# A change to a kernel

A Trainium2 kernel in raw Bass. Each change is traced through the code before it is run; then its result is given, and at the end why.

## The inputs

From the reference program:

~~~python
D_MODEL = 1024
BATCH = 1
SEQ = 1024
DEPTH = 1
DEC_BATCH = 8
DEC_SEQ = 8
PAST_LEN = 4096
PAGE_SIZE = 128
HEAD_DIM = 64
W_A = D_MODEL // 2
W_B = D_MODEL // 4
W_C = D_MODEL // 4
W_MIX = W_A + W_B + W_C
H_A = W_A // HEAD_DIM
KV_A = 2
REP_A = H_A // KV_A
Q_COLS = H_A * HEAD_DIM
KV_COLS = KV_A * HEAD_DIM
L_CMP = 32
SEL_BLOCK = 64
TOP_K = 16
N_LOCAL_FORCED = 2
FORCE_SCORE = 1.0e4
WINDOW = 512
WIN_QBLK = 128
SEL_QBLK = 64
CONV_B = 31
GN_GROUPS = 4
CONV_C = 4
LRU_BLOCKS = 4
LRU_BW = W_C // LRU_BLOCKS
LRU_C = 8.0
NUM_BUCKETS = 32
MAX_DISTANCE = 128
SM_SCALE = HEAD_DIM ** -0.5
EPS = 1e-6
NEG = -1e30
_SIZES = (Q_COLS, KV_COLS, KV_COLS, KV_COLS, KV_COLS, KV_COLS, KV_COLS, 3 * H_A, W_A, 2 * W_B, W_B, W_C, W_C)
D_IN = Q_COLS + 6 * KV_COLS + 3 * H_A + W_A + 3 * W_B + 2 * W_C
kernel_name = 'hymba_nsa_conformer_rglru_step'
~~~

The reference program's inputs, by name, type and shape:

~~~text
x_prompt: float32 [1, 1024, 1024]
x_sample: float32 [8, 8, 1024]
cache_cmp_k: float32 [1, 320, 128, 2, 64]
cache_cmp_v: float32 [1, 320, 128, 2, 64]
cache_sel_k: float32 [1, 320, 128, 2, 64]
cache_sel_v: float32 [1, 320, 128, 2, 64]
cache_win_k: float32 [1, 8, 512, 2, 64]
cache_win_v: float32 [1, 8, 512, 2, 64]
state_conv_b: float32 [1, 8, 30, 256]
state_conv_c: float32 [1, 8, 3, 256]
state_rglru: float32 [1, 8, 256]
page_table: int32 [8, 32]
rel_bias: float32 [32, 8]
g_pre: float32 [1, 1024]
g_post: float32 [1, 1024]
w_in: float32 [1, 1024, 3096]
w_out: float32 [1, 1024, 1024]
w_cmp_k: float32 [1, 32, 64]
w_cmp_v: float32 [1, 32, 64]
conv_b_w: float32 [1, 31, 256]
conv_b_b: float32 [1, 256]
gn_gain: float32 [1, 256]
gn_bias: float32 [1, 256]
w_pw_b: float32 [1, 256, 256]
conv_c_w: float32 [1, 4, 256]
conv_c_b: float32 [1, 256]
w_lru_a: float32 [1, 4, 64, 64]
b_lru_a: float32 [1, 256]
w_lru_x: float32 [1, 4, 64, 64]
b_lru_x: float32 [1, 256]
lru_lambda: float32 [1, 256]
~~~

## The kernel

This version passes the check below. Parts that the changes do not touch are left out, as marked.

~~~python
from contextlib import ExitStack
import numpy as np
import concourse.bass as bass
from concourse import mybir
F32 = mybir.dt.float32
I32 = mybir.dt.int32
ALU = mybir.AluOpType
ACT = mybir.ActivationFunctionType
X = mybir.AxisListType.X
P = 128
D = 1024
T = 1024
NB = 8
DS = 8
S = NB * DS
TOK = T + S
NT = T // P
KD = D // P
HD = 64
G = 2
R = 4
# ... lines 22 to 29 left out
NCB = PAST // L_CMP
# ... lines 31 to 127 left out
def program(nc, dram, outs, scratch):
    with ExitStack() as ctx:
# ... lines 130 to 142 left out
        FREE = at["proj"] + 6 * TOK
# ... lines 144 to 161 left out
        ident = c_("ident")
# ... lines 163 to 179 left out
        late = sb("late", [P, 1536])
# ... lines 181 to 191 left out
        PS = ctx.enter_context(nc.psum_tensor("PS", [P, 8 * 512], F32))
        def bank(b, n=1):
            return PS[:, 512 * b:512 * (b + n)]
# ... lines 195 to 216 left out
        SEM = {}
# ... lines 218 to 242 left out
        def act_strip(act):
            act.wait_ge(startup_evac, 4)
            act.dma_start(scratch["strip"], strip[0:H, :].rearrange("h (o c) -> h o c", o=1).to_broadcast([H, P, SKEW])).then_inc(strip_out, 16)
# ... lines 246 to 273 left out
        def pool_compress(pool):
            pool.wait_ge(rows_ready, 1)
            pool.wait_ge(ld_x[8], 16)
            for n in range(2 * NB):
                src = dram["cmp_k"] if n < NB else dram["cmp_v"]
                if n == NB:
                    pool.wait_ge(k_compressed, 1)
                    pool.dma_start(wcmp, dram["w_cmp_v"].to_broadcast([P, L_CMP * HD])).then_inc(ld_wcmp_v, 16)
# ... lines 282 to 286 left out
        def act_startup(act):
# ... lines 288 to 291 left out
            def loads():
                for u in range(4):
                    act.dma_start(rel[u * BUCKETS:(u + 1) * BUCKETS, 0:H], dram["rel_bias"]).then_inc(ld_rel, 16)
                act.dma_start(rel[:, H:2 * H], dram["rel_bias"][BUCKETS - 1:BUCKETS, :].to_broadcast([P, H])).then_inc(ld_rel, 16)
# ... lines 296 to 300 left out
                act.dma_start(wcmp, dram["w_cmp_k"].to_broadcast([P, L_CMP * HD])).then_inc(ld_wcmp, 16)
                act.dma_start(cwb[:, :], dram["w_small"]).then_inc(ld_wbc, 16)
                act.dma_start(w_gate[:, :, :], dram["w_gate"]).then_inc(ld_wc, 16)
            for n in range(9):
# ... lines 305 to 307 left out
                act.activation(late[0:rows, 0:D], xn[0:rows, n, :], ACT.Square, accum_out=ssq[0:rows, n:n + 1]).then_inc(sq_done, 1)
                act.wait_ge(sq_done, n + 1)
                act.activation(rstd[0:rows, n:n + 1], ssq[0:rows, n:n + 1], ACT.Sqrt, scale=1.0 / D, bias=eps[0:rows, :]).then_inc(rms, 1)
                if n == 4:
                    loads()
        def act_tables(act):
# ... lines 314 to 319 left out
            act.activation(strip[0:H, :], b[0:H, 0:SKEW], ACT.Copy, scale=-1.0).then_inc(startup_evac, 1)
# ... lines 321 to 363 left out
        def act_softplus(act):
# ... lines 365 to 367 left out
            act.activation(spl[:, 2:4], spl[:, 0:2], ACT.Exp, scale=-1.0).then_inc(a_done, 1)
# ... lines 369 to 371 left out
        def act_gates(act, k0, k1):
            for k, (c, t0, n) in enumerate(CC + CC):
                if k0 <= k < k1:
# ... lines 375 to 377 left out
                    bias = p_("b_a" if k < 6 else "b_x", c)
                    act.activation(dst, mail_bank(m)[:, 0:n], ACT.Sigmoid, bias=bias).then_inc(taken[m % 2], 1)
# ... lines 380 to 382 left out
        def act_decay(act, step):
            for c in range(2):
                if step == 0:
                    act.wait_ge(scan_in, c + 1)
                    act.activation(i_gate[c], r_gate(c), ACT.Tanh, scale=spl[:, 10 + c:11 + c]).then_inc(a_done, 1)
                    act.drain()
                    act.activation(r_gate(c), r_gate(c), ACT.Exp, scale=spl[:, 12 + c:13 + c]).then_inc(a_done, 1)
# ... lines 390 to 400 left out
        def act_swish(act):
            for c in range(2):
                act.wait_ge(norm_done, 6 + 3 * (c + 1))
                act.activation(conv[c], conv[c], ACT.Silu, scale=p_("gn_gain", c), bias=p_("gn_bias", c)).then_inc(silu_n, 1)
# ... lines 405 to 448 left out
        def dve_startup(dve):
            def scale(n):
# ... lines 451 to 504 left out
        def dve_xc(dve):
            for s in range(2):
                dve.wait_ge(proj_sb[s], PORDER.index(2) + 1)
# ... lines 508 to 615 left out
        def pe_tables(pe):
# ... lines 617 to 630 left out
            for c in range(2):
                for a in range(2):
                    last = pe.transpose(b[:, 240 * c + 120 * a:240 * c + 120 * (a + 1)],
                                        states[0:120, 256 * a + c * P:256 * a + (c + 1) * P], ident[0:120, 0:120])
# ... lines 635 to 644 left out
        def pe_startup(pe):
            pe.wait_ge(ld_cst, 16)
            def turn(n, h):
                pe.wait_ge(x_scaled, n + 1)
                rows = P if n < NT else S
# ... lines 650 to 652 left out
                for k in range(4):
                    kk = 4 * h + k
                    last = pe.transpose(bank(6 + m % 2)[:, k * P:k * P + rows], xn[0:rows, n, kk * P:(kk + 1) * P], ident[0:rows, 0:rows])
                last.then_inc(x_turned, 1)
            def chunk(s, j, between):
                t0, n = CHUNKS[j]
                for k in range(KD):
# ... lines 660 to 663 left out
                    last = pe.matmul(bank(3 * s + j)[:, 0:n], ring[:, s, k * P:(k + 1) * P], xT[:, k, t0:t0 + n], start=(k == 0), stop=(k == KD - 1))
# ... lines 665 to 677 left out
        def pe_project(pe, n, q0=0, q1=6):
            for q in range(q0, q1):
# ... lines 680 to 684 left out
                for k in range(KD):
                    last = pe.matmul(bank(3 * s + j)[:, 0:w], ring[:, s, k * P:(k + 1) * P],
# ... lines 687 to 689 left out
        def pe_states_c(pe):
            for s in range(2):
                pe.wait_ge(proj_sb[s], PORDER.index(2) + 1)
            b = mail_bank(M_STC)
            bank_free(pe, M_STC)
            for c in range(2):
                x = proj[:, XC + c, :]
                pe.transpose(b[0:3, c * P:(c + 1) * P], x[:, T - 3:T], ident)
                last = pe.transpose(b[0:S, 256 + c * P:256 + (c + 1) * P], x[:, T:], ident)
            post(pe, M_STC, last)
        def pe_states_b(pe):
# ... lines 701 to 703 left out
            for c in range(2):
                pe.transpose(b[0:CB_W - 1, c * P:(c + 1) * P], uu[c][:, T - CB_W + 1:T], ident)
                last = pe.transpose(b[0:S, 256 + c * P:256 + (c + 1) * P], uu[c][:, T:], ident)
            post(pe, M_STB, last)
        def pe_gates(pe, k0, k1):
            if k0 == 0:
                pe.wait_ge(ld_wbc, 16)
                pe.wait_ge(uc_done, 1)
            for k, (c, t0, n) in list(enumerate(CC + CC))[k0:k1]:
# ... lines 713 to 715 left out
        def pe_mean(pe, k0, k1):
            pe.wait_ge(conv_done, 2)
            for k, (c, t0, n) in list(enumerate(CC))[k0:k1]:
# ... lines 719 to 721 left out
        def pe_var(pe, k0, k1):
            for k, (c, t0, n) in list(enumerate(CC))[k0:k1]:
# ... lines 724 to 735 left out
        def pe_last_states(pe):
# ... lines 737 to 739 left out
            for c in range(2):
                last = pe.transpose(mail_bank(m)[0:1 + NB, c * P:(c + 1) * P], i_gate[c][:, T - 1::DS], ident)
            post(pe, m, last)
        def pe_branch_gates(pe):
            pe.wait_ge(ld_wc, 16)
            pe.wait_ge(pads_done, 2)
            for j, (t0, n) in enumerate(CHUNKS):
# ... lines 747 to 753 left out
        def pe_turn_gates(pe):
            bank_free(pe, M_GT)
            pe.wait_ge(gates_sb, 3)
            for n in range(NT + 1):
                w = P if n < NT else S
                last = pe.matmul(mail_bank(M_GT)[0:w, n * 3 * H:(n + 1) * 3 * H], gates_t[:, n * P:n * P + w], c_("fold"), start=True, stop=True)
            post(pe, M_GT, last)
        def carve(a, n):
            return MAIN[:, a:a + n]
        X0 = at["xT"]
        NAT = [VS, VW, KC, VC, KS, KW]
        nat = carve(X0, 6 * 9 * P).rearrange("p (s n c) -> p s n c", s=6, n=9)
        oraw = carve(X0 + 2 * 9 * P, 2 * 4 * 512).rearrange("p (b c n) -> p b c n", b=2, c=4)
        a1 = X0 + 6 * 9 * P
        ptc = carve(a1, NT * G * P).rearrange("p (i g q) -> p i g q", i=NT, g=G)
        prob = carve(a1 + 2048, 4 * 512).rearrange("p (b g n) -> p b g n", b=2, g=G)
        probt = carve(a1 + 4096, 4 * 512).rearrange("p (b g n) -> p b g n", b=2, g=G)
        vb = carve(a1 + 6144, R * P).rearrange("p (r c) -> p r c", r=R)
        oo = carve(a1 + 6656, 2 * R * P).rearrange("p (b n) -> p b n", b=2)
        peaks_p = carve(a1 + 7680, 64).rearrange("p (b u) -> p b u", b=2)
# ... lines 774 to 780 stand in the diff
        vd = carve(X0, 2 * PAST).rearrange("p (b n) -> p b n", b=2)
        selectors = carve(at["proj"] + 2 * TOK, 4 * 3 * P)
        NEW = PAST
        NEW_W = PAST + 3 * DS
        SN = PAST + 4 * DS + WIN
        sd = carve(X0 + 8192, SN)
        a2 = X0 + 8192 + SN
        ptd2 = carve(a2, 2 * 512).rearrange("p (b n) -> p b n", b=2)
        assert a2 + 1024 <= FREE
# ... lines 790 to 792 left out
        kct = late[:, 0:NB * P]
        scd = late[:, NB * P:NB * P + 4 * P].rearrange("p (a n) -> p a n", a=4)
# ... lines 795 to 802 left out
        halves = carve(a1 + 8016, 256)
        pair4 = halves.rearrange("p (a n) -> p a n", a=4)
        kcn_flat = kcn[:, :, :].rearrange("p b c -> p (b c)")
        qbd = kcn_flat[:, 0:NB * Q].rearrange("p (b q) -> p b q", b=NB)
        vnt = kcn_flat[:, NB * Q:NB * Q + NB * 2 * DS]
        mask2 = kcn_flat[:, 640:768]
        osb, osb1 = kcn_flat[:, 768:896], kcn_flat[:, 896:960]
        gd = sb("gd", [P, 4, 3])
        sm = sb("sm", [P, 48])
        sms = [sm[:, :], proj_flat[:, (QT + 3) * TOK:(QT + 3) * TOK + 48]]
# ... lines 813 to 819 stand in the diff
            assert n not in SEM
            SEM[n] = sem(n)
        nat_sb = [sem("nat_act"), sem("nat_dve")]
        kw_ld, vw_ld, dp_sb, dv = [[sem(f"{n}{b}") for b in range(2)] for n in "kw_ld vw_ld dp_sb dv".split()]
        kd_ld, vd_ld = [[sem(f"{n}{b}") for b in range(4)] for n in "kd_ld vd_ld".split()]
        ld_wo = [sem("ld_wo0"), sem("ld_wo1")]
        xo_ld, y_st = [sem(f"xo_ld{b}") for b in range(3)], [sem(f"y_st{b}") for b in range(3)]
        def wait_projections(eng, i=NPROJ // 2):
            for s in range(2):
                eng.wait_ge(proj_sb[s], i)
        def pe_natural(pe):
            wait_projections(pe)
            for n in range(9):
                w = P if n < NT else S
# ... lines 834 to 836 left out
                for s, c in enumerate(NAT):
                    last = pe.transpose(b[0:w, s * P:(s + 1) * P], proj[:, c, n * P:n * P + w], ident)
                last.then_inc(SEM["nat_ps"], 1)
        NAT_DVE = [5, 7]
        def natural(eng, copy, mine):
            for j, n in enumerate(mine):
                w = P if n < NT else S
# ... lines 844 to 846 left out
        def nat_bank(n):
            return bank(2 * (n % 3), 2)
# ... lines 849 to 858 left out
        def sp_natural(sp):
            for k, key in enumerate(("win_k", "win_v")):
                sp.dma_start(outs[11 + 2 * k][0, :, 0:WIN - DS].rearrange("b w g d -> b w (g d)"), dram[key][:, DS:, :]).then_inc(out_done, 16)
            wait_natural(sp)
            for s, o in ((2, 2), (3, 4), (4, 6), (0, 8)):
                sp.dma_start(outs[o][0, 0].rearrange("(n p) g d -> p n (g d)", p=P), nat[:, s, 0:NT, :]).then_inc(SEM["nat_out"], 16)
                sp.dma_start(outs[o + 1][0].rearrange("b t g d -> (b t) (g d)"), nat[0:S, s, 8, :]).then_inc(SEM["nat_out"], 16)
            for s, o in ((5, 10), (1, 12)):
                sp.dma_start(outs[o][0, 0].rearrange("(n p) g d -> p n (g d)", p=P), nat[:, s, NT - WIN // P:NT, :]).then_inc(SEM["nat_out"], 16)
                sp.dma_start(outs[o + 1][0, :, WIN - DS:].rearrange("b t g d -> b t (g d)"), nat[0:S, s, 8, :]).then_inc(SEM["nat_out"], 16)
        def dve_prompt_blocks(dve):
            wait_projections(dve, 8)
            q = proj[:, QT:QT + R, :]
            dve.tensor_scalar(q[:, :, 0:T], q[:, :, 0:T], -HD ** -0.5, None, ALU.mult)
            dve.tensor_scalar(q[:, :, T:], q[:, :, T:], HD ** -0.5, None, ALU.mult)
            dve.memset(kcb, 0.0)
            for k, (c, w) in enumerate(((KC, "wk"), (VC, "wv"))):
                wb = p_(w, 0, L_CMP).rearrange("p (o j) -> p o j", o=1).to_broadcast([P, T // L_CMP, L_CMP])
# ... lines 877 to 880 left out
                dve.tensor_reduce(kcs[:, k, :], prod, X, ALU.add)
            dve.drain()
            for g in range(G):
                dve.tensor_scalar(kcb[g * HD:(g + 1) * HD, g * 32:(g + 1) * 32], kcs[g * HD:(g + 1) * HD, 0, :], -1.0, None, ALU.mult)
            dve.tensor_copy(vc4.rearrange("p (r n) -> p r n", r=R), kcs[:, 1:2, :].to_broadcast([P, R, 32]))
            dve.drain().then_inc(SEM["kc_ready"], 1)
        def pe_prompt_blocks(pe):
            pe.wait_ge(SEM["kc_ready"], 1)
            bank_free(pe, M_VC)
            post(pe, M_VC, pe.transpose(mail_bank(M_VC)[:, 0:P], vc4, ident))
        def pe_prompt_scores(pe, m):
            bank_free(pe, m)
            s = mail_bank(m).rearrange("p (i r n) -> p i r n", i=2, r=R)
            for j in range(2):
                i = 2 * (m - M_PC) + j
                for r in range(R):
# ... lines 897 to 901 left out
        def dve_prompt_scores(dve, m):
            o = sc.rearrange("p (i g r n) -> p i g r n", i=NT, r=R, g=G)
            posted(dve, m)
            for j in range(2):
                i = 2 * (m - M_PC) + j
                s = mail_bank(m)[:, j * 256:(j + 1) * 256].rearrange("p (r g n) -> p g r n", r=R, g=G)
                b = cbias[:, :, 28 - 4 * i:60 - 4 * i].rearrange("p (g r) n -> p g r n", g=G)
                last = dve.tensor_tensor(o[:, i], s, b, ALU.add)
            last.then_inc(taken[m % 2], 1)
        def dve_prompt_cmp(dve):
            dve.wait_ge(taken[(M_PC + 3) % 2], (M_PC + 3) // 2 + 1)
            rows = sc.rearrange("p (h n) -> p h n", n=32)
            spread = lambda x: x.rearrange("p (h o) -> p h o", o=1).to_broadcast([P, 64, 32])
            dve.drain()
            dve.tensor_reduce(mc, rows, X, ALU.max)
# ... lines 917 to 920 left out
        def dve_prompt_norm(dve):
            rows = sc.rearrange("p (h n) -> p h n", n=32)
            spread = lambda x: x.rearrange("p (h o) -> p h o", o=1).to_broadcast([P, 64, 32])
            dve.wait_ge(SEM["cmp_exp"], 1)
            dve.tensor_reduce(lc, rows, X, ALU.add)
# ... lines 926 to 934 left out
        def act_prompt_exp(act):
            act.wait_ge(SEM["cmp_max"], 1)
            act.activation(sc, sc, ACT.Exp).then_inc(SEM["cmp_exp"], 1)
        def pe_prompt_turn(pe):
            pe.wait_ge(SEM["cmp_p"], 1)
            wait_natural(pe)
            for k in range(2 * NT):
                last = pe.transpose(bank(0, 4)[:, k * P:(k + 1) * P], sc[:, k * P:(k + 1) * P], ident)
            last.then_inc(SEM["cmp_pt_ps"], 1)
        def act_prompt_turn(act):
            act.wait_ge(SEM["cmp_pt_ps"], 1)
            flat = ptc.rearrange("p i g q -> p (i g q)")
            for h in range(2):
                act.activation(flat[:, h * T:(h + 1) * T], bank(2 * h, 2), ACT.Copy)
# ... lines 949 to 954 left out
        def pe_decode_keys(pe):
            pe.wait_ge(k_compressed, 1)
            for m in range(M_KT, M_KT + 2):
                bank_free(pe, m)
                for b in range(4):
                    last = pe.transpose(mail_bank(m)[:, b * P:(b + 1) * P], kcn[:, 4 * (m - M_KT) + b, :], ident)
# ... lines 961 to 968 left out
        def dve_decode_queries(dve):
# ... lines 970 to 972 left out
            for g in range(G):
                rows = slice(g * HD, (g + 1) * HD)
                for r in range(R):
                    dve.tensor_copy(qbd[rows].rearrange("p b (g t r) -> p b g t r", g=G, r=R)[:, :, g, :, r],
                                    proj[rows, QT + r, T:].rearrange("p (b t) -> p b t", b=NB))
            dve.drain().then_inc(SEM["qbd_ready"], 1)
        def dve_new_values(dve):
            wait_projections(dve, 10)
            for k, c in enumerate((VS, VW)):
# ... lines 982 to 1001 left out
        def dve_decode_scores(dve):
            posted(dve, M_TG)
            hm = c_("head").rearrange("p (o h) -> p o h", o=1).to_broadcast([P, 12, H])
            dve.tensor_tensor(gtmp[:, :, :], mail_bank(M_TG)[:, 0:96].rearrange("p (a h) -> p a h", h=H), hm, ALU.mult).then_inc(taken[M_TG % 2], 1)
            dve.wait_ge(taken[M_TG % 2], M_TG // 2 + 1)
            dve.tensor_reduce(gd[:, :, :].rearrange("p a b -> p (a b)"), gtmp[:, :, :], X, ALU.add)
            posted(dve, M_DC)
            spread = lambda x: x.rearrange("p (a o) -> p a o", o=1).to_broadcast([P, 4, P])
            bias = dec_bias[:, 0:NCB].rearrange("p (o n) -> p o n", o=1).to_broadcast([P, 4, P])
            dve.tensor_tensor(scd, mail_bank(M_DC).rearrange("p (a n) -> p a n", a=4), bias, ALU.add).then_inc(taken[M_DC % 2], 1)
            dve.wait_ge(taken[M_DC % 2], M_DC // 2 + 1)
            dve.tensor_reduce(sm[:, 0:4], scd, X, ALU.max)
            dve.drain()
            dve.tensor_tensor(scd, scd, spread(sm[:, 0:4]), ALU.subtract).then_inc(SEM["dc_sub"], 1)
        def dve_decode_norm(dve):
            spread = lambda x: x.rearrange("p (a o) -> p a o", o=1).to_broadcast([P, 4, P])
            dve.wait_ge(SEM["dc_exp"], 1)
            dve.tensor_reduce(sm[:, 4:8], scd, X, ALU.add)
# ... lines 1020 to 1028 left out
        def act_decode_exp(act):
            act.wait_ge(SEM["dc_sub"], 1)
            act.activation(scd, scd, ACT.Exp).then_inc(SEM["dc_exp"], 1)
        def pe_importance(pe):
# ... lines 1033 to 1039 left out
            for pr in range(4):
                last = pe.transpose(mail_bank(M_DPT)[:, pr * P:(pr + 1) * P], scd[:, pr, :], ident)
# ... lines 1042 to 1058 left out
        def pe_masks(pe):
# ... lines 1060 to 1065 left out
            for h in range(2):
                m = M_VN + h
                bank_free(pe, m)
                for b in range(4):
                    last = pe.transpose(mail_bank(m)[0:2 * DS, b * P:(b + 1) * P], vnt[:, (4 * h + b) * 2 * DS:(4 * h + b + 1) * 2 * DS], ident)
                post(pe, m, last)
        def act_masks(act):
            posted(act, M_MASK)
            act.activation(halves, mail_bank(M_MASK)[:, 0:4 * NBLK], ACT.Copy).then_inc(taken[M_MASK % 2], 1)
            for h in range(2):
                posted(act, M_VN + h)
# ... lines 1077 to 1090 stand in the diff
                heads = 1 if nk_ == 3 else 4 // nk_
                for r0 in range(0, R, heads):
                    STEPS.append((i, c, br, k0, nk_, kind, r0, heads))
                PARTS.append((i, c, first, len(STEPS)))
            TILE_STEPS[i] = (first_step, len(STEPS))
            TILE_PARTS[i] = len(parts)
# ... lines 1097 to 1102 stand in the diff
        SECOND = set()
        while n < len(PARTS):
            i, c, a, b = PARTS[n]
            if b - a == 1 and n + 1 < len(PARTS) and PARTS[n + 1][3] - PARTS[n + 1][2] == 1:
                BATCH.append([a, a + 1])
                SECOND.add(n + 1)
                n += 2
            else:
                BATCH += [list(range(k, min(k + 2, b))) for k in range(a, b, 2)]
                n += 1
        B_OF = {k: b for b, ks in enumerate(BATCH) for k in ks}
        PART_OF = {k: n for n, p in enumerate(PARTS) for k in range(p[2], p[3])}
        def batch(b):
            return BATCH[b] if 0 <= b < len(BATCH) else []
        ROUND = [("s", k) for k in BATCH[0]]
        for b in range(len(BATCH)):
            ROUND += [("t", k) for k in BATCH[b]] + [("s", k) for k in batch(b + 1)]
        PLACE = {x: n for n, x in enumerate(ROUND)}
        def score_set(k, g):
            return bank(2 * (PLACE["s", k] % 3) + g)
        def turn_set(k, g):
            return bank(2 * (PLACE["t", k] % 3) + g)
        def values_bank(n):
            return bank(7 if n in SECOND else 6)
        def done_batch(i):
            return B_OF[TILE_STEPS[i][1] - 1]
        SLOTS = [(b, j) for b in range(1, len(BATCH) + 1) for j in range(len(BATCH[b - 1]))
                 if not any(PART_OF[k] in SECOND for k in BATCH[b - 1])]
        TAIL = len(BATCH) + 1
        SLOTS += [(TAIL, j) for j in range(2 * R)]
        SIDE, at_slot = [], 0
        for i in ORDER:
            for c in [None] + [PARTS[n][1] for n in range(FIRST_PART[i], LAST_PART[i] + 1)]:
                while SLOTS[at_slot][0] < done_batch(i) + (c is not None):
                    at_slot += 1
                SIDE.append((SLOTS[at_slot], i, "cmp" if c is None else "weight", c))
                at_slot += 1
        LAST_SIDE = {i: max(m for m, x in enumerate(SIDE) if x[1] == i) for i in ORDER}
        def dve_pairs_prepare(dve):
# ... lines 1142 to 1146 left out
            for r in range(R):
                dve.tensor_copy(vb[32 * r:32 * r + 32, r, :], vct[32 * r:32 * r + 32, :])
            dve.drain().then_inc(SEM["vb_ready"], 1)
        def act_pairs(act):
            def evac(k):
                for g in range(G):
                    n = width(k)
                    act.wait_ge(SEM["t_ps"], 2 * k + g + 1)
                    if k >= 2:
                        act.wait_ge(SEM["pv_ps"], k - 1)
# ... lines 1157 to 1168 stand in the diff
                act.activation(gap, gap, ACT.Exp).then_inc(SEM["stat_exp"], 1)
            for b, ks in enumerate(BATCH):
                for k in ks:
                    exp(k)
                for i in range(NT - 1, 3, -1):
                    if done_batch(i) == b:
                        join(i)
                for k in ks:
                    evac(k)
        def dve_pairs(dve):
            def peak(k):
                i, c, br, k0, nk_, kind, r0, heads = STEPS[k]
                n = width(k)
                dve.wait_ge(SEM["s_ps"], k + 1)
# ... lines 1183 to 1189 stand in the diff
                            v = s.rearrange("p (a n) -> p a n", a=2)
                            dve.tensor_tensor_reduce(v, v, diag[:, 0:h + 1:h, :], 1.0, BIG, ALU.add, ALU.min, m).then_inc(SEM["s_max"], 1)
                        else:
                            dve.tensor_tensor(s[:, n - 2 * P:], s[:, n - 2 * P:], diag[:, h, :], ALU.add)
                            dve.drain()
                            dve.tensor_reduce(m, s, X, ALU.min).then_inc(SEM["s_max"], 1)
                    else:
                        v = s.rearrange("p (h n) -> p h n", h=heads)
                        if kind == "near":
                            dve.tensor_tensor(v, v, diag[:, h:h + heads, 2 * P - nk_ * P:], ALU.add)
                            dve.drain()
                        if kind == "edge":
# ... lines 1202 to 1217 stand in the diff
            def gaps(i):
                pk, gp, w, top = views(i)
                dve.tensor_tensor(top, pk[:, :, 0, :], pk[:, :, 1, :], ALU.min)
                dve.drain()
                for f in range(2):
# ... lines 1223 to 1234 stand in the diff
                    dve.tensor_tensor(top, w[:, :, 0, :], w[:, :, 1, :], ALU.add)
                    dve.drain()
                    dve.reciprocal(lsum, lsum)
                    dve.drain()
                    dve.tensor_tensor(by_head, by_head, gate, ALU.mult)
                    dve.drain()
                    for f in range(2):
                        last = dve.tensor_tensor(w[:, :, f, :], gp[:, :, f, :], top, ALU.mult)
# ... lines 1243 to 1284 stand in the diff
            for m, (at_, i, kind, c) in enumerate(SIDE):
                if kind == "weight":
# ... lines 1287 to 1298 stand in the diff
                pe.wait_ge(SEM["side_sb"], m)
            behind = [n for n in SECOND if B_OF[PARTS[n][2]] + 1 < at_[0]]
            if behind:
                pe.wait_ge(SEM["o_sb2"], max(behind) + 1)
            if kind == "cmp":
                for r in range(R):
                    for g in range(G):
                        last = pe.matmul(bank(7)[g * HD:(g + 1) * HD, r * P:(r + 1) * P], vb[:, r, g * HD:(g + 1) * HD], ptc[:, i, g, :], start=True, stop=True)
            else:
                pe.wait_ge(SEM["w_ready"], ORDER.index(i) + 1)
# ... lines 1309 to 1315 stand in the diff
            for h in range(2):
                pe.wait_ge(taken[(M_VN + h) % 2], (M_VN + h) // 2 + 1)
            pe.wait_ge(SEM["vb_ready"], 1)
            def place_free(kind, k):
                n = PLACE[kind, k] - 3
                if n >= 0:
                    before, m = ROUND[n]
                    pe.wait_ge(SEM["p_sb"] if before == "s" else SEM["t_sb"], 2 * m + 2)
            def scores(k):
                i, c, br, k0, nk_, kind, r0, heads = STEPS[k]
                place_free("s", k)
                for h in range(heads):
                    for g in range(G):
                        rows = slice(g * HD, (g + 1) * HD)
                        last = pe.matmul(score_set(k, g)[:, h * nk_ * P:(h + 1) * nk_ * P], proj[rows, QT + r0 + h, i * P:(i + 1) * P],
                                         proj[rows, (KS, KW)[br], k0 * P:(k0 + nk_) * P], start=True, stop=True)
                last.then_inc(SEM["s_ps"], 1)
            def turn(k):
                for g in range(G):
                    pe.wait_ge(SEM["p_sb"], 2 * k + g + 1)
                    if g == 0:
                        place_free("t", k)
                    for e in range(width(k) // P):
                        last = pe.transpose(turn_set(k, g)[:, e * P:(e + 1) * P], prob[:, k % 2, g, e * P:(e + 1) * P], ident)
                    last.then_inc(SEM["t_ps"], 1)
            def values(k):
                i, c, br, k0, nk_, kind, r0, heads = STEPS[k]
                n = PART_OF[k]
                if k == PARTS[n][2]:
                    if n in SECOND:
                        pe.wait_ge(SEM["side_sb"], sum(x[0][0] <= B_OF[k] for x in SIDE))
                    else:
                        free = max((m for m in range(n) if m not in SECOND), default=-1)
                        pe.wait_ge(SEM["o_sb2"], free + 1) if free >= 0 else None
                for g in range(G):
                    pe.wait_ge(SEM["t_sb"], 2 * k + g + 1)
                for e in range(nk_):
                    for g in range(G):
                        p = probt[:, k % 2, g, 0:width(k)].rearrange("p (h e q) -> p h e q", h=heads, e=nk_)[:, :, e, :]
                        o = values_bank(n)[g * HD:(g + 1) * HD, r0 * P:(r0 + heads) * P].rearrange("p (h q) -> p h q", h=heads)
                        last = pe.matmul(o, nat[:, br, k0 + e, g * HD:(g + 1) * HD], p, start=(e == 0), stop=(e == nk_ - 1))
                last.then_inc(SEM["pv_ps"], 1)
            for k in BATCH[0]:
                scores(k)
            for b in range(TAIL + 1):
                for j, k in enumerate(batch(b - 1)):
                    values(k)
                    for m, item in enumerate(SIDE):
                        if item[0] == (b, j):
                            pe_side(pe, m)
                for k in batch(b):
                    turn(k)
                if b == len(BATCH) - 1:
                    pe_decode_keys_turn(pe, 0, 0)
                for k in batch(b + 1):
                    scores(k)
        TAIL_SIDES = [m for m, item in enumerate(SIDE) if item[0][0] == TAIL]
        NC = PAST // 512
        ROUNDS = 5
        QUARTERS = [(b2, g, 32 * (2 * b2 + g)) for b2 in range(2) for g in range(G)]
# ... lines 1376 to 1384 left out
        def keys_bank(b2):
            return bank(KEYS + b2)
        def turned_bank(c):
            return bank(TURNED + c % 2)
        def scores_bank(r, c):
            return bank(SCORED + k_no(r, c) % 2)
        def gather(p):
            o = bank(6 + p % 2)
            return o[:, 0:HD], o[:, HD:2 * HD], o[:, 2 * HD:3 * HD], o[:, 3 * HD:3 * HD + P], o[:, 3 * HD + P:3 * HD + P + 2 * DS]
# ... lines 1394 to 1402 left out
        def pool_values(pool, pr, h):
            for b2 in range(2):
                pool.indirect_dma_start(vd[:, b2, h * 2048:(h + 1) * 2048], None, half_rows("sel_v"),
                                        bass.IndirectOffsetOnAxis(row8[:, 2 * pr + b2, h:h + 1], 0)).then_inc(vd_ld[2 * h + b2], 16)
        def pool_first_keys(pool):
            pool.wait_ge(taken[M_MASK % 2], M_MASK // 2 + 1)
            pool.wait_ge(SEM["cmp_pt_ps"], 1)
            pool.wait_ge(so_out, 16 * N_SO)
            pool.wait_ge(k_compressed, 2)
            for h in range(2):
                pool_keys(pool, 0, h)
# ... lines 1414 to 1421 stand in the diff
                        pool.wait_ge(SEM["kused"], 2 * rnd + h + 1)
# ... lines 1423 to 1429 stand in the diff
                    sp.dma_start(dst[:, b2, :], dram[src][2 * pr + b2].rearrange("(p j) c -> p (j c)", p=P)).then_inc(ld[b2], 16)
            sp.wait_ge(SEM["s_max"], 2 * NS)
            window(0, "win_k", kw_d, kw_ld)
            window(0, "win_v", vw_d, vw_ld)
            for rnd in range(4):
                if rnd < 3:
                    sp.wait_ge(SEM["wkused"], rnd + 1)
                    window(rnd + 1, "win_k", kw_d, kw_ld)
                if rnd == 3:
# ... lines 1439 to 1442 left out
                if rnd >= 1:
                    sp.wait_ge(SEM["wvused"], rnd)
                    window(rnd, "win_v", vw_d, vw_ld)
# ... lines 1446 to 1453 left out
        def act_decode(act):
            def keys(r, c):
# ... lines 1456 to 1458 left out
                act.activation(ktc[:, k_no(r, c) % 2].rearrange("p b n -> p (b n)"), bank(KEYS, 2), ACT.Copy).then_inc(SEM["kt_sb"], 1)
            def exp(p, n):
# ... lines 1461 to 1466 left out
                act.activation(sd[:, a:b], sd[:, a:b], ACT.Exp, bias=sm[:, 40:41] if n < 5 else sm[:, 41:42],
                               accum_out=sm[:, 28 + n:29 + n] if n < 5 else sm[:, 43:44]).then_inc(SEM["ex_d"], 1)
            keys(0, 0)
            for rnd in range(ROUNDS):
                r, p = rnd, rnd - 1
                for c in range(NC + 1):
                    if p >= 0 and c in EXP_SLOT:
                        exp(p, EXP_SLOT[c])
                    if p == 0 and c == 0:
                        act.wait_ge(SEM["oz"], NT)
# ... lines 1477 to 1482 left out
        def dve_decode(dve):
# ... lines 1484 to 1486 left out
            def mask(r):
                dve.tensor_copy(mask2.rearrange("p (n k) -> p n k", k=2),
                                halves[:, r * NBLK:(r + 1) * NBLK].rearrange("p (n o) -> p n o", o=1).to_broadcast([P, NBLK, 2]))
                dve.drain()
            def peak(r, c):
                peaks = sms[r % 2][:, 16:16 + NC + 3]
                dve.wait_ge(SEM["sd_ps"], k_no(r, c) + 1)
                if r >= 1:
                    dve.wait_ge(SEM["dp_ps"], p_no(r - 1, c) + 1)
                s = scores_bank(r, c)
                if c < NC:
                    v = s.rearrange("p (j k) -> p j k", j=4)
                    e = v[:, :, P - NEAR:]
                    dve.tensor_tensor(e, e, near[:, 4 * c:4 * c + 4, :], ALU.add)
                    dve.drain()
                    m = mask2.rearrange("p (o k) -> p o k", o=1).to_broadcast([P, 4, P])
                    dve.tensor_tensor_reduce(sd[:, c * 512:(c + 1) * 512].rearrange("p (j k) -> p j k", j=4), v, m, 1.0, NEG,
                                             ALU.add, ALU.max, peaks[:, c:c + 1]).then_inc(SEM["sd_used"], 1)
                else:
                    dve.tensor_tensor_reduce(sd[:, NEW_W + DS:], s, win, 1.0, NEG, ALU.add, ALU.max, peaks[:, NC + 2:NC + 3]).then_inc(SEM["sd_used"], 1)
                    dve.drain()
                    dve.tensor_reduce(sms[r % 2][:, 41:42], peaks[:, NC + 1:], X, ALU.max, negate=True).then_inc(SEM["mx_win"], 1)
            def new_tokens(r):
# ... lines 1510 to 1514 left out
                dve.tensor_tensor(two, gather(r)[4].rearrange("p (k t) -> p k t", k=2),
                                  new.rearrange("p (o t) -> p o t", o=1).to_broadcast([P, 2, DS]), ALU.add)
                dve.drain()
                dve.tensor_reduce(peaks[:, NC:NC + 2], two, X, ALU.max)
                dve.drain()
                dve.tensor_reduce(sms[r % 2][:, 40:41], peaks[:, 0:NC + 1], X, ALU.max, negate=True).then_inc(SEM["mx_sel"], 1)
            def finish(p):
# ... lines 1522 to 1524 left out
                dve.tensor_reduce(sm[:, 42:43], sm[:, 28:33], X, ALU.add)
# ... lines 1526 to 1535 left out
                dve.tensor_tensor(osb.rearrange("p (k d) -> p k d", k=2), osb1.rearrange("p (o d) -> p o d", o=1).to_broadcast([P, 2, HD]),
                                  blocks.rearrange("p (o d) -> p o d", o=1).to_broadcast([P, 2, HD]), ALU.add).then_inc(SEM["o_sb"], 1)
            def gate(p):
                dve.wait_ge(SEM["ot_ps"], p + 1)
                for g in range(G):
                    rows = slice(g * HD, (g + 1) * HD)
                    o = gather(p)[3][rows].rearrange("p (b g t r) -> p g r b t", b=2, g=G, r=R)[:, g]
                    z = proj[rows, ZA:ZA + R, p * 2 * DS + T:(p + 1) * 2 * DS + T].rearrange("p r (b t) -> p r b t", b=2)
# ... lines 1544 to 1546 left out
            for rnd in range(ROUNDS):
                r, p = rnd, rnd - 1
                if r < 4:
                    mask(r)
                for c in range(NC + 1):
                    if p == 0 and c == 1:
                        dve.wait_ge(SEM["oz"], NT)
# ... lines 1554 to 1562 left out
                    if c == 3 and p >= 1:
                        gate(p - 1)
                    if r < 4:
                        peak(r, c)
            finish(3)
            gate(3)
# ... lines 1569 to 1583 left out
        def pe_decode(pe):
            def scores(r, c):
                if c == NC - 1:
                    if r == 0:
                        pe.wait_ge(SEM["side_sb"], len(SIDE))
                        pe.wait_ge(SEM["o_sb2"], len(PARTS))
# ... lines 1590 to 1643 left out
            def result(p):
                pe.wait_ge(SEM["o_sb"], p + 1)
                pe.transpose(gather(p)[3], osb, ident).then_inc(SEM["ot_ps"], 1)
# ... lines 1647 to 1694 left out
        def sp_output(sp):
            sp.wait_ge(SEM["oz"], NT)
            sp.dma_start(gpost, dram["g_post"].to_broadcast([P, D])).then_inc(SEM["ld_gp"], 16)
# ... lines 1698 to 1701 left out
            for h in range(2):
                sp.dma_start(gpost_s[S * h:S * (h + 1), :], dram["g_post"][:, h * 512:(h + 1) * 512].to_broadcast([S, 512])).then_inc(SEM["ld_gp"], 16)
# ... lines 1704 to 1748 left out
        def act_output(act):
            act.wait_ge(SEM["vused"], 8)
            for m, n in enumerate(OUT):
                for h in range(HALVES[m]):
# ... lines 1753 to 1755 left out
                    act.activation(junk, out_bank(m, h), ACT.Square, accum_out=sq).then_inc(SEM["y_sq"], 1)
                act.wait_ge(SEM["y_ms"], m + 1)
                act.activation(rstd[:, m:m + 1], rstd[:, m:m + 1], ACT.Sqrt).then_inc(SEM["y_rt"], 1)
        def dve_output(dve):
            dve.wait_ge(SEM["ld_gp"], 48)
            for m, n in enumerate(OUT):
# ... lines 1762 to 1767 left out
                if n == NT:
                    gain(0)
                    dve.wait_ge(SEM["y_fold"], 1)
                    dve.tensor_scalar(root, bank(TURNED)[:, 0:1], 1.0 / D, EPS, ALU.mult, ALU.add).then_inc(SEM["y_ms"], 1)
# ... lines 1772 to 2053 left out
~~~

## The check

Each version is built for the chip and then run in the instruction-level simulator with its race detector on. The run must end, and the outputs must be finite and agree with the reference within bounds. A version can fail by a data race, a semaphore race, a deadlock, NaN or inf, wrong values, a read of memory that it has not written, or a refusal by the build. The simulator fills memory that was never written with NaN and refuses most reads of bytes that still belong to an earlier tile.

## Change 1, to the kernel above

~~~diff
--- before.py
+++ after.py
@@ -774,7 +774,10 @@
         sums = carve(a1 + 7744, 64).rearrange("p (b u) -> p b u", b=2)
         gap, lsum, wgt = carve(a1 + 7808, 32), carve(a1 + 7840, 16), carve(a1 + 7856, 32)
         vct = carve(a1 + 7888, P)
-        assert a1 + 8272 <= FREE
+        wgt_s, peaks_s, sums_s = [carve(a1 + 8272 + 16 * n, 16) for n in range(3)]
+        oraw_s = late[:, 0:2 * 512].rearrange("p (c n) -> p c n", c=2)
+        oo_s = late[:, 2 * 512:3 * 512]
+        assert a1 + 8320 <= FREE
         sc = carve(at["proj"], 2048)
         kd = carve(0, 2 * PAST).rearrange("p (b n) -> p b n", b=2)
         wo = carve(0, KD * D).rearrange("p (k n) -> p k n", k=KD)
@@ -813,7 +816,7 @@
         topk = kcn_flat[:, 896:968]
         names = """bc_done nat_ps nat_out kc_ready vb_ready cmp_max cmp_exp cmp_p cmp_pt_ps cmp_pt kct_sb
             qbd_ready dc_sub dc_exp dc_pair dc_p ld_sel topk_done vnt_ready za_silu
-            s_ps s_max p_sb t_ps t_sb pv_ps side_ps side_sb o_sb2 stat_gap stat_exp w_ready mixing oz
+            s_ps s_max p_sb t_ps t_sb pv_ps side_ps side_sb o_sb2 stat_gap stat_exp w_ready row_sum mixing oz
             kt_ps kt_sb dpair kused vused wkused wvused sd_ps sn_ps sd_used mx_sel mx_win ex_d dp_ps o_d o_sb ot_ps
             ld_gp y_ps y_sq y_ms y_rt y_gain y_fold y_out""".split()
         for n in names:
@@ -1077,14 +1080,27 @@
                 act.activation(vn[0:2 * DS, h * 512:(h + 1) * 512], mail_bank(M_VN + h)[0:2 * DS, :], ACT.Copy).then_inc(taken[(M_VN + h) % 2], 1)
         BIG = 3e38
         STEPS, TILE_STEPS, TILE_PARTS, PARTS = [], {}, {}, []
-        ORDER = list(range(NT - 1, -1, -1))
+        ORDER = [7, 0, 6, 1, 5, 2, 4, 3]
+        def before(i):
+            same = [n for n, x in enumerate(ORDER) if n < ORDER.index(i) and ((x < 4 and i < 4) or (x >= 4 and i >= 4 and x % 2 == i % 2))]
+            return max(same, default=-1) + 1
+        def raw(i, c):
+            return oraw_s[:, c, :] if i < 4 else oraw[:, i % 2, c, :]
+        def mixed(i):
+            return oo_s if i < 4 else oo[:, i % 2, :]
+        def peaks_of(i):
+            return peaks_s if i < 4 else peaks_p[:, i % 2, :]
+        def sums_of(i):
+            return sums_s if i < 4 else sums[:, i % 2, :]
+        def weights_of(i):
+            return wgt_s if i < 4 else wgt
         for i in ORDER:
             first_step = len(STEPS)
             if i < 4:
                 parts = [(0, 0, i + 1, "near"), (1, 0, i + 1, "near")]
             else:
                 parts = [(0, 0, i - 3, "far"), (0, i - 3, 4, "near"), (1, i - 4, 1, "edge"), (1, i - 3, 4, "near")]
-            order = [0, 1, 3, 2] if i in (5, 7) else [2, 0, 1, 3] if i == 6 else [2, 1, 3, 0] if i == 4 else [0, 1]
+            order = [0, 1] if i < 4 else [0, 1, 3, 2] if i % 2 else [2, 0, 1, 3]
             for c in order:
                 br, k0, nk_, kind = parts[c]
                 first = len(STEPS)
@@ -1097,6 +1113,7 @@
         NS = len(STEPS)
         FIRST_PART = {i: next(n for n, p in enumerate(PARTS) if p[0] == i) for i in ORDER}
         LAST_PART = {i: max(n for n, p in enumerate(PARTS) if p[0] == i) for i in ORDER}
+        SUMMED = [k for k in range(NS) if STEPS[k][7] == R]
         def width(k):
             return STEPS[k][4] * STEPS[k][7] * P
         BATCH, n = [], 0
@@ -1157,12 +1174,17 @@
                     act.activation(probt[:, k % 2, g, 0:n], turn_set(k, g)[:, 0:n], ACT.Copy).then_inc(SEM["t_sb"], 1)
             def exp(k):
                 i, c, br, k0, nk_, kind, r0, heads = STEPS[k]
+                if k - 2 in SUMMED:
+                    act.wait_ge(SEM["row_sum"], SUMMED.index(k - 2) + 1)
                 for g in range(G):
                     act.wait_ge(SEM["s_max"], 2 * k + g + 1)
                     for h in range(heads):
                         u = c * 8 + (r0 + h) * 2 + g
+                        if heads == R:
+                            last = act.activation(prob[:, k % 2, g, h * P:(h + 1) * P], score_set(k, g)[:, h * P:(h + 1) * P], ACT.Exp, scale=-1.0, bias=peaks_of(i)[:, u:u + 1])
+                            continue
                         last = act.activation(prob[:, k % 2, g, h * nk_ * P:(h + 1) * nk_ * P], score_set(k, g)[:, h * nk_ * P:(h + 1) * nk_ * P],
-                                              ACT.Exp, scale=-1.0, bias=peaks_p[:, i % 2, u:u + 1], accum_out=sums[:, i % 2, u:u + 1])
+                                              ACT.Exp, scale=-1.0, bias=peaks_of(i)[:, u:u + 1], accum_out=sums_of(i)[:, u:u + 1])
                     last.then_inc(SEM["p_sb"], 1)
             def join(i):
                 act.wait_ge(SEM["stat_gap"], 8 - i)
@@ -1183,7 +1205,7 @@
                 for g in range(G):
                     s = score_set(k, g)[:, 0:n]
                     u0 = c * 8 + r0 * 2 + g
-                    m = peaks_p[:, i % 2, u0:u0 + 2 * heads - 1:2]
+                    m = peaks_of(i)[:, u0:u0 + 2 * heads - 1:2]
                     h = 1 + g * R + r0
                     if heads == 1 and kind == "near":
                         if n == 512:
@@ -1202,16 +1224,24 @@
                             dve.tensor_tensor(v, v, c_("winmask").rearrange("p (o n) -> p o n", o=1).to_broadcast([P, heads, P]), ALU.add)
                             dve.drain()
                         dve.tensor_reduce(m, v, X, ALU.min).then_inc(SEM["s_max"], 1)
+            def row_sums(k):
+                i, c, br, k0, nk_, kind, r0, heads = STEPS[k]
+                dve.wait_ge(SEM["p_sb"], 2 * k + 2)
+                for g in range(G):
+                    u = c * 8 + g
+                    last = dve.tensor_reduce(sums_of(i)[:, u:u + 2 * R - 1:2], prob[:, k % 2, g, :].rearrange("p (h n) -> p h n", h=R), X, ALU.add)
+                last.then_inc(SEM["row_sum"], 1)
+                dve.drain()
             def part_out(n):
                 i, c, first, end = PARTS[n]
                 dve.wait_ge(SEM["pv_ps"], end)
                 if n == 0:
                     dve.wait_ge(SEM["nat_out"], 16 * N_NAT)
-                if n == FIRST_PART[i] and i < NT - 2:
-                    dve.wait_ge(SEM["oz"], ORDER.index(i) - 1)
-                dve.tensor_copy(oraw[:, i % 2, c, :], values_bank(n)).then_inc(SEM["o_sb2"], 1)
+                if n == FIRST_PART[i] and before(i) > 0:
+                    dve.wait_ge(SEM["oz"], before(i))
+                dve.tensor_copy(raw(i, c), values_bank(n)).then_inc(SEM["o_sb2"], 1)
             def views(i):
-                pk = peaks_p[:, i % 2, :].rearrange("p (b f u) -> p b f u", b=2, u=8)
+                pk = peaks_of(i).rearrange("p (b f u) -> p b f u", b=2, u=8)
                 gp = gap.rearrange("p (b f u) -> p b f u", b=2, u=8)
                 w = wgt.rearrange("p (b f u) -> p b f u", b=2, u=8)
                 return pk, gp, w, lsum.rearrange("p (b u) -> p b u", b=2)
@@ -1223,12 +1253,12 @@
                     last = dve.tensor_tensor(gp[:, :, f, :], top, pk[:, :, f, :], ALU.subtract)
                 last.then_inc(SEM["stat_gap"], 1)
             def weights(i):
-                pk, gp, w, top = views(i)
-                l = sums[:, i % 2, 0:8 * TILE_PARTS[i]]
+                l = sums_of(i)[:, 0:8 * TILE_PARTS[i]]
                 gate = gate_n[:, i, H:3 * H].rearrange("p (b g r) -> p b r g", b=2, g=G)
                 by_head = lsum.rearrange("p (b r g) -> p b r g", b=2, g=G)
                 dve.wait_ge(SEM["p_sb"], 2 * TILE_STEPS[i][1])
                 if i >= 4:
+                    pk, gp, w, top = views(i)
                     dve.wait_ge(SEM["stat_exp"], 8 - i)
                     dve.tensor_tensor(wgt, gap, l, ALU.mult)
                     dve.drain()
@@ -1243,42 +1273,49 @@
                 else:
                     dve.reciprocal(lsum, l)
                     dve.drain()
-                    last = dve.tensor_tensor(wgt[:, 0:16].rearrange("p (b r g) -> p b r g", b=2, g=G), by_head, gate, ALU.mult)
+                    last = dve.tensor_tensor(wgt_s.rearrange("p (b r g) -> p b r g", b=2, g=G), by_head, gate, ALU.mult)
                 last.then_inc(SEM["w_ready"], 1)
             def side(m):
                 at_, i, kind, c = SIDE[m]
                 dve.wait_ge(SEM["side_ps"], m + 1)
                 if kind == "cmp":
-                    if i < NT - 2:
-                        dve.wait_ge(SEM["oz"], ORDER.index(i) - 1)
-                    dve.tensor_copy(oo[:, i % 2, :], bank(7)).then_inc(SEM["side_sb"], 1)
+                    if before(i) > 0:
+                        dve.wait_ge(SEM["oz"], before(i))
+                    dve.tensor_copy(mixed(i), bank(7)).then_inc(SEM["side_sb"], 1)
                 else:
-                    o = oraw[:, i % 2, c, :]
+                    o = raw(i, c)
                     dve.tensor_tensor(o, o, bank(7), ALU.mult).then_inc(SEM["side_sb"], 1)
             dve.wait_ge(strip_in, 16)
             wait_natural(dve)
-            for k in BATCH[0]:
-                peak(k)
+            peak(BATCH[0][0])
             for b in range(TAIL + 1):
-                for j, k in enumerate(batch(b - 1)):
-                    if k + 1 == PARTS[PART_OF[k]][3]:
-                        part_out(PART_OF[k])
-                        dve.drain()
-                    for m, item in enumerate(SIDE):
-                        if item[0] == (b, j):
-                            side(m)
+                for j in range(2):
+                    if j < len(batch(b - 1)):
+                        k = batch(b - 1)[j]
+                        if k + 1 == PARTS[PART_OF[k]][3]:
+                            part_out(PART_OF[k])
+                            dve.drain()
+                        for m, item in enumerate(SIDE):
+                            if item[0] == (b, j):
+                                side(m)
+                    if j == 0:
+                        for k in batch(b)[1:]:
+                            peak(k)
+                        for i in ORDER:
+                            if i >= 4 and done_batch(i) == b:
+                                dve.drain()
+                                gaps(i)
                 for m, item in enumerate(SIDE):
                     if item[0][0] == b == TAIL:
                         side(m)
+                for k in batch(b):
+                    if k in SUMMED:
+                        row_sums(k)
                 for i in ORDER:
                     if done_batch(i) == b:
                         weights(i)
-                for k in batch(b + 1):
+                for k in batch(b + 1)[:1]:
                     peak(k)
-                for i in ORDER:
-                    if i >= 4 and done_batch(i) - 1 == b:
-                        dve.drain()
-                        gaps(i)
         def pool_pairs(pool):
             pool.wait_ge(SEM["za_silu"], 2)
             added = 0
@@ -1287,12 +1324,12 @@
                     pool.wait_ge(SEM["side_sb"], m + 1)
                     if added:
                         pool.wait_ge(SEM["mixing"], added)
-                    pool.tensor_tensor(oo[:, i % 2, :], oo[:, i % 2, :], oraw[:, i % 2, c, :], ALU.add).then_inc(SEM["mixing"], 1)
+                    pool.tensor_tensor(mixed(i), mixed(i), raw(i, c), ALU.add).then_inc(SEM["mixing"], 1)
                     added += 1
                     if m == LAST_SIDE[i]:
                         pool.wait_ge(SEM["mixing"], added)
                         z = proj[:, ZA:ZA + R, i * P:(i + 1) * P]
-                        pool.tensor_tensor(z, oo[:, i % 2, :].rearrange("p (r q) -> p r q", r=R), z, ALU.mult).then_inc(SEM["oz"], 1)
+                        pool.tensor_tensor(z, mixed(i).rearrange("p (r q) -> p r q", r=R), z, ALU.mult).then_inc(SEM["oz"], 1)
         def pe_side(pe, m):
             at_, i, kind, c = SIDE[m]
             if m > 0:
@@ -1309,7 +1346,7 @@
                 for r in range(R):
                     for g in range(G):
                         u = c * 8 + 2 * r + g
-                        last = pe.matmul(bank(7)[g * HD:(g + 1) * HD, r * P:(r + 1) * P], wgt[:, u:u + 1].to_broadcast([P, HD]), ident, start=True, stop=True)
+                        last = pe.matmul(bank(7)[g * HD:(g + 1) * HD, r * P:(r + 1) * P], weights_of(i)[:, u:u + 1].to_broadcast([P, HD]), ident, start=True, stop=True)
             last.then_inc(SEM["side_ps"], 1)
         def pe_pairs(pe):
             pe.wait_ge(SEM["cmp_pt"], 1)
@@ -1414,8 +1451,6 @@
         def pool_decode(pool):
             pool.wait_ge(SEM["oz"], NT)
             pool.wait_ge(SEM["nat_out"], 16 * N_NAT)
-            for h in range(2):
-                pool_values(pool, 0, h)
             for rnd in range(4):
                 for h in range(2):
                     if rnd < 3:
@@ -1423,7 +1458,7 @@
                         pool_keys(pool, rnd + 1, h)
                     if rnd >= 1:
                         pool.wait_ge(SEM["vused"], 2 * (rnd - 1) + h + 1)
-                        pool_values(pool, rnd, h)
+                    pool_values(pool, rnd, h)
         def sp_decode(sp):
             def window(pr, src, dst, ld):
                 for b2 in range(2):
~~~

### Trace

1. Hunks in order.
   - Carves `wgt_s`, `peaks_s` and `sums_s` at `a1+8272` (48 columns). Places `oraw_s` and `oo_s` in `late`. The assert grows to `a1 + 8320 <= FREE`.
   - Adds semaphore `row_sum`.
   - `ORDER` becomes `[7,0,6,1,5,2,4,3]`, with helpers `before`, `raw`, `mixed` and so on, and new part orders.
   - Adds `SUMMED`.
   - ACT `exp` waits on `row_sum` and drops `accum_out` for four-head steps.
   - `peak` uses the helper buffers.
   - Adds `row_sums`; `part_out` waits `oz` at `before(i)`.
   - `weights` and `side` use the helpers. The DVE loop splits the peaks of a batch and moves `gaps`.
   - Pool mixing and PE weights use the helpers.
   - `pool_values(pool, 0, h)` moves into the round loop.

2. Space: 8272 + 3*16 = 8320, which matches the new assert. `late` is 1536 wide, and 1024 + 512 = 1536 fits. `kct` and `scd` share `late`. They serve the decode scores (M_DC) and the transposes (M_DPT), which belong to the earlier mail phase. PE waits for the M_VN evacuations before the pair loop, and DVE's first pair copies wait on `pv_ps`. Where `vn` lies is left out, so nothing is claimed about it.

3. Steps and parts by hand. `heads = 1 if nk_ == 3 else 4 // nk_`, so a part with nk=1 has one step, nk=2 has two, and nk=3 or 4 has four.
   - Tile 7, order [0,1,3,2]: part 0 is steps 0-3, part 1 is 4-7, part 2 is 8-11, part 3 (edge) is step 12.
   - Tile 0: part 4 is step 13, part 5 is step 14.
   - Tile 6, order [2,0,1,3]: part 6 (edge) is step 15, part 7 is 16-19, part 8 is 20-23, part 9 is 24-27.
   - Tile 1: parts 10 and 11, steps 28-31. Tile 5: parts 12-15, steps 32-42. Tile 2: parts 16 and 17, steps 43-50.
   - Tile 4: part 18 is step 51, part 19 is step 52, parts 20 and 21 are 53-60. Tile 3: steps 61-68. NS = 69.

4. Batches. Batches 0-5 cover steps 0-11. At n=3 both parts 3 and 4 have one step, so batch 6 = [12,13] and `SECOND.add(4)`. At n=5 both parts 5 and 6 have one step, so batch 7 = [14,15] and `SECOND.add(6)`. Batch 8 = [16,17]. Later, parts 18 and 19 pair as [51,52] in batch 26. Two SECOND pairs therefore stand back to back, in batches 6 and 7. Under the old order the pairs were 7/6 edges, 5/4 edges and tile 0, never adjacent.

5. `values_bank` gives bank 7 to parts 4 and 6. What keeps `values(15)` (part 6) from overwriting bank 7 before DVE copies part 4 out? Its own wait is `pe.wait_ge(SEM["side_sb"], sum(x[0][0] <= B_OF[k] for x in SIDE))` with B_OF = 7. SIDE: `done_batch(7)` = 6, so the cmp side of tile 7 sits at (6,0). Slots at b=7 and b=8 are excluded because batches 6 and 7 hold SECOND parts, so the next side is (9,0). The sum is 1, a side that DVE finishes in its loop 6. It says nothing about part 4.

6. `values(14)` (part 5) comes just before on PE. `free = max((m for m in range(n) if m not in SECOND))` with n=5 gives 3, so the wait is `o_sb2 >= 4`. The copy of part 4 is the fifth increment. That wait does not cover it.

7. Could `t_sb` cover it? `values(15)` needs `t_sb` up to 32, from ACT's `evac(15)`. That follows `exp(15)`, which waits `s_max` for step 15 and `row_sum` for step 13. In DVE loop 7 the new order is: j=0, `part_out(3)`, then `for k in batch(b)[1:]: peak(k)`, which is `peak(15)`; only then j=1 with `part_out(4)`. `peak(14)` and the `row_sums` of 12 and 13 ran at the end of loop 6. All of ACT's inputs from DVE thus precede `part_out(4)`.

8. Other edges into `evac(14)` and `evac(15)`: `t_ps` and `pv_ps >= 13` and `>= 14`, both from PE itself. PE in loop 7 issues `turn(14)`, `turn(15)`, `scores(16)` and `scores(17)`, whose `place_free` waits name `p_sb` or `t_sb` of steps up to 15. `exp(16)` waits for `row_sum` of 14, but it comes after `evac(15)` on ACT. `join(7)` waits `stat_gap` 1, given in DVE loop 6. None passes through `o_sb2 >= 5`.

9. The conflicting access is `dve.tensor_copy(raw(i, c), values_bank(n))` for part 4, reading bank 7 after `pv_ps >= 14`. PE has reached 14 after `values(13)`, then goes on to `values(15)`, writing bank 7 over all partitions in both g halves. `before(0)` is 0, so DVE adds no wait, but nothing makes PE wait either. By timing the copy is probably first, since two turns and two evacuations lie between. Timing is not an order: the Trainium skill's PSUM page requires a semaphore guard per bank and quadrant, and says the engines are not arbitrated.

10. The later pair: part 19 (step 52, bank 7) has no SECOND part just before it, and part 6 was copied long before. Its side count covers the sides through batch 26. This one is ordered.

11. Small-tile buffers. The tile 0 sides fall at (11,0), (11,1) and (12,0). `weights(1)` writes `wgt_s` at the end of loop 15, after DVE took `side_ps` for those. `part_out(10)` waits `oz >= 2`, and the second `oz` is tile 0's. Shared `wgt`: tile 7's sides end in loop 10 and `weights(6)` runs in loop 13. Closed.

12. `row_sums(13)` waits `p_sb >= 28` at the end of loop 6. `peak(13)` ran earlier in that loop, so no cycle appears. `exp(14)` and `exp(15)` overwrite `prob` only after `row_sum` 1 and 2. The increment is on the second reduce; a queue-ordered first read precedes it on DVE.

13. `stat_gap` is raised in order 7,6,5,4, matching `8 - i`. `gaps` in loop b precedes ACT's need in the same batch and depends only on peaks already made. No deadlock is seen. In `pool_decode`, round 0 waits `kused` for keys before `pool_values(pool, 0, h)`. Round 0 of decode has only scores, so this closes too.

14. Weighing: the back-to-back SECOND pairs leave PE's write of bank 7 for part 6 unordered with DVE's read for part 4, on every build. The values would likely still come out right, but a race detector that follows semaphore order should report it. The forecast is a data race on PSUM bank 7.

Verdict before the run: it fails with a data race (chance of passing: 8 in 100).

### Result

The version failed with a data race.

~~~text
PsumBankConflict: PSUM bank conflict (core 0): PE WRITE(PS) and the earlier DVE READ(PS) both use PSUM bank 7, partitions 0-31, and nothing orders them: the earlier instruction is DVE instruction #611 and engine PE is only synchronized with DVE instructions through #610.
Prior Instruction I-3051 : DVE TensorCopy wait:S[pv_ps]>=14 out=[dt.float32@late_set:[[1536, 128], [1, 512]]] in=[dt.float32@PS_set+3584:[[4096, 128], [1, 512]]]  update:S[o_sb2]++1
Current Instruction I-5425 :  PE Matmult wait:S[t_sb]>=32 out=[dt.float32@PS_set+3584:[[4096, 64], [1, 512]]] in=[dt.float32@main_set+20224:[[43008, 128], [1, 512]], dt.float32@main_set+9600:[[43008, 128], [1, 64]]] start_tensor_calc=True stop_tensor_calc=True tile_size=(128, 64) tile_position=(0, 0) 
~~~

## Trying a fix

Steps 5 to 9 found it: DVE's I-3051, waiting `pv_ps` 14, copies part 4 from bank 7; PE's I-5425, waiting `t_sb` 32, opens part 6 there. PE is synchronized through DVE #610, not #611. A SECOND part must also wait for the preceding SECOND part's `o_sb2`.

~~~diff
--- before.py
+++ after.py
@@ -1382,4 +1382,7 @@
                     if n in SECOND:
                         pe.wait_ge(SEM["side_sb"], sum(x[0][0] <= B_OF[k] for x in SIDE))
+                        held = max((m for m in SECOND if m < n), default=-1)
+                        if held >= 0:
+                            pe.wait_ge(SEM["o_sb2"], held + 1)
                     else:
                         free = max((m for m in range(n) if m not in SECOND), default=-1)
~~~

Part 6 now waits for `o_sb2` 5, raised by the copy of part 4; part 19 waits for 7. That copy needs only `pv_ps` 14, given by `values(13)`, and DVE reaches it without `values(15)`, so no cycle arises. Later increments follow the counted ones on DVE. No space changes. The remaining risk is a hidden fault, such as another use of `late` in left-out lines; a pass is likelier than not. Chance of passing: 77 in 100.

The patched version passed the check.

The pass confirms that the added `o_sb2` wait closes the reported pair without a deadlock; the patched version was not run on a chip. The patch cures the fault and gives up only the chance for part 6's first write to run ahead of part 4's copy. Part 19's wait repeats order that already held. No other printed place needs mending. The doubt about `late` rested on left-out lines, and the simulator found nothing there.

## Why change 1 failed

The deciding rule is that a new use of a PSUM bank must be ordered after the evacuation of its previous user, guarded by bank and quadrant as the Trainium skill's PSUM page requires, because hardware does not arbitrate. Before the change, paired batches were never adjacent: sides on bank 7 came between them, and the `behind` wait in `pe_side` covered the copy. A chip is exposed to a collision or overwritten values.

The trace in hindsight. The forecast was right. Steps 5 to 8 decided it: the `side_sb` count of 1, `o_sb2` >= 4 against the needed 5, and `peak(15)` ahead of `part_out(4)`. Recounted and standing: NS = 69, batches 6, 7 and 26, `SECOND` parts 4, 6 and 19, side slots (6,0), (9,0) and (11,0), and `oz` >= 2 at part 10. Step 2's view of `late` and step 13's view of decode rounds rested partly on left-out lines; the patched version's pass supports both in the simulator only. Step 9's remark that the copy is probably first and step 14's that the values would likely still come out right were guesses; the report names the DVE copy as the earlier instruction in the simulator, and no run tests the second. No second fault showed.

To carry over. When a change reorders work over a bank chosen by a class such as `SECOND`, list successive users of that bank and check that some wait, direct or through a chain of semaphores, orders each new use after the previous user's evacuation, not just after other readers of the bank.
